# A change to a kernel

A Trainium2 kernel in Tile. Each change is traced through the code before it is run; then its result is given, and at the end why.

## The inputs

From the reference program:

~~~python
D_MODEL = 1024
BATCH = 1
SEQ = 512
DEPTH = 2
DEC_BATCH = 1
DEC_SEQ = 1024
PAST_LEN = 128
N_MIXERS = 2
N_A_LAYERS = (DEPTH + 1) // 2
N_B_LAYERS = DEPTH // 2
A_HEADS = 8
A_Q_LORA = 384
A_KV_LORA = 256
A_NOPE = 128
A_ROPE = 64
A_V = 128
A_WIDTH = A_HEADS * A_V
A_IN = A_Q_LORA + A_KV_LORA + A_ROPE + A_WIDTH
ROPE_THETA = 10000.0
Q_BLOCK = 128
B_WIDTH = 2 * D_MODEL
B_GROUPS = 8
B_GROUP_DIM = B_WIDTH // B_GROUPS
B_CHUNK = 128
B_IN = 3 * B_WIDTH
RMS_EPS = 1e-6
LN_EPS = 1e-5
kernel_name = "hybrid_mla_gmlp_encoder"
_first_inputs = setup_inputs
_narrow_inputs = setup_inputs
~~~

The reference program's inputs, by name, type and shape:

~~~text
x_prompt: float32 [1, 512, 1024]
x_sample: float32 [1, 1024, 1024]
norm_g: float32 [2, 1024]
final_g: float32 [1024]
a_w_in: float32 [1, 1024, 1728]
a_q_norm: float32 [1, 384]
a_kv_norm: float32 [1, 256]
a_w_q_up: float32 [1, 384, 1536]
a_w_kv_up: float32 [1, 256, 2048]
a_w_out: float32 [1, 1024, 1024]
b_w_in: float32 [1, 1024, 6144]
b_ln_g: float32 [1, 2048]
b_ln_b: float32 [1, 2048]
b_w_s: float32 [1, 8, 128, 128]
b_b_s: float32 [1, 8, 128]
b_w_out: float32 [1, 2048, 1024]
~~~

## The kernel

This version passes the check below. Parts that the changes do not touch are left out, as marked.

~~~python
from contextlib import ExitStack
import numpy as np
import concourse.bass as bass
import concourse.tile as tile
from concourse import mybir
from concourse.masks import make_identity
F32 = mybir.dt.float32
F32R = mybir.dt.float32r
AF = mybir.ActivationFunctionType
ALU = mybir.AluOpType
AX = mybir.AxisListType
D = 1024
KD = D // 128
TP, TS = 512, 1024
HEADS = 8
SCALE = float((128 + 64) ** -0.5)
RMS_EPS = 1e-6
LN_EPS = 1e-5
# ... lines 19 to 24 stand in the diff
        self.pos = {k: i for i, k in enumerate(order)}
        self.raw, self.parts = {}, {}
        self.n_dma = self.n_split = 0
# ... lines 28 to 36 stand in the diff
        hi = self.pool.tile([128, 1024], F32R, tag="w_hi", bufs=3, name="w_hi")
        lo = self.pool.tile([128, 1024], F32R, tag="w_lo", bufs=3, name="w_lo")
        self.nc.scalar.copy(hi[:, :n], raw[:, :n])
        self.nc.vector.tensor_tensor(
            out=lo[:, :n], in0=raw[:, :n], in1=hi[:, :n].bitcast(F32), op=ALU.subtract)
        self.parts[self.order[i]] = hi, lo
    def reach(self, keys):
        last = max([self.pos[k] for k in keys], default=-1)
        if last < 0:
            return
        n = len(self.order)
        while self.n_split < min(last + 1 + self.ahead, n) or (
                self.n_dma < min(last + 1 + self.dma_ahead, n)):
            if self.n_dma < n and self.n_dma - self.n_split < 3 and (
                    self.n_dma < last + 1 + self.dma_ahead):
                self._load(self.n_dma)
                self.n_dma += 1
            elif self.n_split < min(last + 1 + self.ahead, n):
# ... lines 55 to 58 left out
    def get(self, key):
        return self.parts[key]
def trunk_kernel(tc, A):
    nc = tc.nc
    pe, act, dve, pool_e = nc.tensor, nc.scalar, nc.vector, nc.gpsimd
    es = ExitStack()
    opened = {}
    def open_pool(name, side="left", **kw):
        es_p = ExitStack()
        p = es_p.enter_context(tc.tile_pool(
            name=name, bufs=1, side=side, reuse_waits="tile", **kw))
        opened[name] = es_p
        return p
    def close_pool(name):
        opened.pop(name).close()
    srcs = {}
    for i in range(14):
        srcs["wa", i] = A["wa"][i]
    for h in range(HEADS):
        srcs["wh", h] = A["wh"][h]
# ... lines 79 to 90 stand in the diff
    prog = []
    def step(fn, *keys):
# ... lines 93 to 99 stand in the diff
        return st["tp"].tile([128, C], dtype, tag="tmp", bufs=5, name=name)
    def mm3(out, terms):
        n = len(terms)
        for i, (lh, ll, rh, rl) in enumerate(terms):
            pe.matmul(out, lh, rh, start=(i == 0), stop=False)
            pe.matmul(out, lh, rl, start=False, stop=False)
            pe.matmul(out, ll, rh, start=False, stop=(i == n - 1))
    def split(hi, lo, src):
        act.copy(hi, src)
        dve.tensor_tensor(out=lo, in0=src, in1=hi.bitcast(F32), op=ALU.subtract)
    def ident4():
        return st["ident"].unsqueeze(1).to_broadcast([128, 4, 128])
    def v4(t):
        return t.rearrange("p (a b) -> p a b", a=4)
    def token_pow(ms, n_feat, eps, n=4):
        dve.tensor_scalar(out=ms[:, :n], in0=ms[:, :n], scalar1=1.0 / n_feat, scalar2=eps,
                          op0=ALU.mult, op1=ALU.add)
        r = st["tp"].tile([128, 4], F32, tag="rstd", bufs=4, name="rstd")
        pool_e.tensor_tensor(out=r[:, :n], in0=ms[:, :n], in1=st["mhalf"][:, :n], op=ALU.pow)
# ... lines 119 to 125 left out
    def ones_mm(parts):
        ps = mm_tile("ps_n")
        pe.matmul(ps, st["onesr"], parts[0], start=True, stop=False)
        pe.matmul(ps, st["onesr"], parts[1], start=False, stop=True)
        return ps
    def norm_r(parts, n_feat, eps=RMS_EPS):
        ps = ones_mm(parts)
        dg = tmp("dg")
# ... lines 134 to 137 left out
    def norm_d(r):
        dg = tmp("dg")
        dve.tensor_tensor(out=v4(dg), in0=ident4(), in1=r.unsqueeze(2).to_broadcast([128, 4, 128]),
                          op=ALU.mult)
        return split_tmp(dg)
    def rstd_of(acc, n_feat, eps=RMS_EPS):
        ps = mm_tile("ps_st")
# ... lines 145 to 149 left out
    def bcast_rstd(r):
        ps = mm_tile("ps_bc")
        for j in range(4):
            pe.matmul(ps[:, ksl(j)], r[:, j:j + 1].to_broadcast([128, 128]),
                      st["ident"], start=True, stop=True)
        return ps
    def sq_acc(acc, src, first, on_dve=False):
        if first:
            s = acc
        elif st["acc_n"] == 4:
            s = st["ap"].tile([128, C], F32, tag="sq", bufs=2, name="sq")
        else:
            s = tmp("sq")
        if on_dve:
            dve.tensor_tensor(out=s, in0=src, in1=src, op=ALU.mult)
        else:
            act.activation(out=s, in_=src, func=AF.Square)
        if not first:
            pool_e.tensor_tensor(out=acc, in0=acc, in1=s, op=ALU.add)
    def vec(i):
        return st["vec"][:, i:i + 1]
    def new_acc():
# ... lines 172 to 178 stand in the diff
        st["ident"] = const.tile([128, 128], F32, name="ident")
        make_identity(nc, st["ident"])
        ones = tmp("ones")
        dve.memset(ones[:, :128], 1.0)
        st["onesr"] = const.tile([128, 128], F32R, name="onesr")
# ... lines 184 to 191 stand in the diff
        act.copy(st["mhalf"], st["mhalf"])
        for g in range(3):
            for k in range(KD):
                st["x1d", g, k] = st["dram"].tile([128, C], F32, name=f"x1_{g}_{k}")
    step(setup)
    def xsrc(b, k, c):
        return A["x" + b][k][:, c * C:(c + 1) * C]
    def ksl(k):
        return slice(k * 128, (k + 1) * 128)
    class AIn:
        def __init__(self, b, n_ch):
            self.b, self.n_ch = b, n_ch
        def open_in(self, side):
            st["ip", self.b] = st["ap"] = open_pool("in" + self.b, side=side)
            st["acc_n"] = 2 * self.n_ch
            for c in range(self.n_ch):
                st["acc", self.b, c] = new_acc()
        def load_split(self, k, c, sq_on_dve=False):
# ... lines 210 to 213 left out
            hi = ip.tile([128, C], F32R, name=f"h_hi{k}_{c}")
            lo = ip.tile([128, C], F32R, name=f"h_lo{k}_{c}")
# ... lines 216 to 229 left out
        def stats2(self, c):
            if self.b == "s":
                bc = bcast_rstd(st.pop(("r0", self.b, c)))
            else:
                bc = ones_mm(st.pop(("n1", self.b, c)))
# ... lines 235 to 237 left out
        def mm(self, f, c):
            wh, wl = st["W"].get(("wa", f))
# ... lines 240 to 242 left out
        def evac(self, f, c):
            b, n_ch = self.b, self.n_ch
            ps = st.pop(("aps", b, f, c))
            rbc = st["rbc", b, c]
            cc = slice(c * C, (c + 1) * C)
            if f < 5:
                if c == 0:
                    st["raw", b, f] = st["gp", b].tile(
                        [128, n_ch * C], F32, tag="g", bufs=8, name="raw")
                raw = st["raw", b, f][:, cc]
                dve.tensor_tensor(out=raw, in0=ps, in1=rbc, op=ALU.mult)
                first = f in (0, 3)
# ... lines 255 to 257 left out
            elif f == 5:
# ... lines 259 to 270 left out
                if c == 0:
                    for nm in ("krh", "krl"):
                        st[nm, b] = st["krp", b].tile([128, n_ch * C], F32R, name=nm)
# ... lines 274 to 289 left out
        def lat2(self, kv, c):
            b = self.b
            bc = (bcast_rstd if b == "s" else ones_mm)(st.pop(("l1", b, kv, c)))
            cc = slice(c * C, (c + 1) * C)
            for f in (3, 4) if kv else (0, 1, 2):
                raw = st["raw", b, f][:, cc]
# ... lines 296 to 300 left out
                hi, lo = st["lat", b, f]
                split(hi[:, cc], lo[:, cc], raw)
    def a_in_s():
        a = AIn("s", 2)
        def begin():
# ... lines 306 to 309 left out
            W = st["W"]
# ... lines 311 to 315 left out
        def mm_part(f, c, ks):
            wh, wl = st["w0"][f]
            ps = st["aps", "s", f, c]
            for k in ks:
                hh, hl = st["h", "s", k, c]
# ... lines 321 to 323 left out
        def k_step(k, c):
            def fn():
                if c == 0:
                    raw = st["W"].pool.tile([128, 384], F32, tag="w_raw", bufs=3, name="w0raw")
                    nc.sync.dma_start(out=raw, in_=A["wa0"][k])
                a.load_split(k, c, sq_on_dve=(c == 0))
                if c == 0:
                    for f in range(3):
                        split(st["w0"][f][0][:, ksl(k)], st["w0"][f][1][:, ksl(k)], raw[:, ksl(f)])
                if c == 1 and k == 0:
                    t = [big_tile(), big_tile()]
                    for f in range(3):
                        st["aps", "s", f, 1] = t[f // 2][:, (f % 2) * C:(f % 2 + 1) * C]
                if c == 0 or k < 4:
                    for f in range(3):
                        mm_part(f, c, [k])
                elif k == 7:
                    for f in range(3):
                        mm_part(f, c, range(4, 8))
# ... lines 343 to 353 left out
        extra = {
# ... lines 355 to 378 left out
        prep = [begin] + [lambda k=k: a.load_split(k, 0) for k in range(KD)]
# ... lines 380 to 384 left out
        extra = {
            0: [lambda: a.stats1(0)],
            2: [lambda: a.stats2(0), begin2] + [lambda f=f: a.evac(f, 0) for f in range(2)],
            5: [lambda: a.lat0(0, 0)],
            6: [lambda: a.lat1(0, 0)],
            7: [lambda: a.lat0(1, 0)],
# ... lines 391 to 393 left out
        steps = []
# ... lines 395 to 402 left out
    def attention(b, n_ch):
        T = n_ch * C
# ... lines 405 to 412 left out
            def fn():
                wh, wl = st["W"].get(("wh", h))
                ps = mm_tile()
                cc = slice(c * C, (c + 1) * C)
                mm3(ps, [(wh[:, ksl(3 + k)], wl[:, ksl(3 + k)],
                          st["lat", b, 3 + k][0][:, cc], st["lat", b, 3 + k][1][:, cc])
                         for k in range(2)])
                if c == 0:
                    st["k", h] = [st["at", b].tile([128, T], F32R, tag="k" + x, bufs=2, name="k" + x)
                                  for x in "hl"]
                split(st["k", h][0][:, cc], st["k", h][1][:, cc], ps)
            return fn, ("wh", h)
        def p_q(h, c):
            def fn():
                wh, wl = st["W"].get(("wh", h))
                ps = mm_tile()
                cc = slice(c * C, (c + 1) * C)
                mm3(ps, [(wh[:, ksl(k)], wl[:, ksl(k)],
                          st["lat", b, k][0][:, cc], st["lat", b, k][1][:, cc])
                         for k in range(3)])
                st["q", h, c] = [st["at", b].tile([128, C], F32R, tag="q" + x, bufs=2, name="q" + x)
                                 for x in "hl"]
                split(st["q", h, c][0], st["q", h, c][1], ps)
# ... lines 436 to 457 left out
                    t = st["at", b].tile([128, C], F32R, tag="qr", bufs=2 + n_ch, name="qr")
# ... lines 459 to 464 left out
        def p_v(p, i):
            def fn():
                wh, wl = st["W"].get(("wp", p))
                ps = mm_tile()
                for e in range(2):
                    tt = ksl(2 * i + e)
                    mm3(ps[:, e * 256:(e + 1) * 256],
                        [(st["lat", b, 3 + k][0][:, tt], st["lat", b, 3 + k][1][:, tt],
                          wh[:, 384 + k * 256:640 + k * 256], wl[:, 384 + k * 256:640 + k * 256])
                         for k in range(2)])
                t = [st["at", b].tile([128, 2, 256], F32R, tag=f"v{x}{i}", bufs=1, name="v" + x)
                     for x in "hl"]
                split(t[0].rearrange("p a b -> p (a b)"), t[1].rearrange("p a b -> p (a b)"), ps)
                st["v", p, i] = t
            return fn, ("wp", p)
        def scores(i):
            h, blk = divmod(i, nb)
# ... lines 482 to 496 left out
        def softmax1(i):
            s = st["s", i]
            sm = st["at", b].tile([128, 4, ns], F32, tag="sm", bufs=4, name="sm")
# ... lines 500 to 503 left out
            pt = st["at", b].tile([128, ns, T], F32, tag="p", bufs=2, name="p")
# ... lines 505 to 508 left out
        def softmax2(i):
            pt, sm = st["p", i]
# ... lines 511 to 523 left out
        def transp_evac(i):
            for j2, ps in enumerate(st.pop(("pst", i))):
                hf, e = (j2, i % 2) if n_ch == 2 else (0, j2)
                if e == 0:
                    st["pt", hf] = [st["at", b].tile([128, 4, 256], F32R, tag=f"pt{x}{hf}", bufs=1,
                                                     name="pt" + x) for x in "hl"]
                hi, lo = (t[:, :, ksl(e)] for t in st["pt", hf])
                split(hi, lo, ps.rearrange("p (a b) -> p a b", a=4))
        def pv(ci):
# ... lines 533 to 544 left out
        first = [(begin,)] + [p_k(0, c) for c in range(n_ch)] + [p_q(0, 0)] + p_qr(0, 0)
# ... lines 546 to 617 left out
    class AOut:
        def __init__(self, b, n_ch, g0):
            self.b, self.n_ch, self.g0 = b, n_ch, g0
        def split_go(self, h, c):
            t = [st["go_pool"].tile([128, C], F32R, name=f"go{x}{h}") for x in "hl"]
            cc = slice(c * C, (c + 1) * C)
            split(t[0], t[1], st["gate", self.b, h][:, cc])
            st["go", self.b, h, c] = t
        def out(self, f, c):
            g = self.g0 + c
            x = tmp("x")
            nc.sync.dma_start(out=x, in_=xsrc(self.b, f, c))
            wh, wl = st["W"].get(("wao", f))
            ps = mm_tile()
            mm3(ps, [(wh[:, ksl(k)], wl[:, ksl(k)], *st["go", self.b, k, c]) for k in range(KD)])
            dve.tensor_tensor(out=x, in0=ps, in1=x, op=ALU.add)
            nc.sync.dma_start(out=st["x1d", g, f], in_=x)
            if f == 0:
                st["acc1", g] = new_acc()
            sq_acc(st["acc1", g], x, f == 0)
        def stats0(self, c):
            g = self.g0 + c
            st["n1", g] = split_tmp(st.pop(("acc1", g)))
# ... lines 641 to 660 stand in the diff
            for j in range(8):
                d = 8 * i + j
                o = ksl(j // 2)
# ... lines 664 to 772 stand in the diff
            st["fr"] = norm_d(norm_r(st.pop("f0"), D))
        def fin2():
# ... lines 775 to 781 stand in the diff
        def half_norm(hf, sq):
            ps = mm_tile("ps_st")
            for j in range(2):
                js = ksl(2 * hf + j)
                pe.matmul(ps[:, j:j + 1], st["acc2", g][:, js], st["one"][:, 0:1],
                          start=True, stop=False)
                pe.matmul(ps[:, j:j + 1], sq[:, ksl(j)], st["one"][:, 0:1], start=False, stop=True)
            ms = ms_tile()
            dve.tensor_copy(ms[:, 0:2], ps[:, 0:2])
            st["hr"] = token_pow(ms, D, RMS_EPS, 2)
        def half_scale(hf):
            r = st.pop("hr")
            ps = mm_tile("ps_bc")
# ... lines 795 to 809 stand in the diff
                pe.matmul(ps, wh[:, ksl(kk)], sh, start=(k == 0), stop=False)
# ... lines 811 to 820 stand in the diff
                    sq_acc(st["acc2", g], y, f == 0)
# ... lines 822 to 828 stand in the diff
                else:
# ... lines 830 to 846 stand in the diff
        return fin0, fin1, fin2
    def steps(lst):
        for s in lst:
            step(*s)
    a_in_s()
    first_s, main_s = attention("s", 2)
    first_p, main_p = attention("p", 1)
    steps(first_s)
    prep_p, mm_p = a_in_p(first_p)
    weave = [(57 + (0 if i == 0 else min(1 + (i - 1) * 6 // 8, 7)), f) for i, f in enumerate(prep_p)]
    main_s(weave, [mm_p[0], mm_p[2]])
    steps(mm_p[1:2] + mm_p[3:])
    out_s, out_p = AOut("s", 2, 0), AOut("p", 1, 2)
    def open_out0():
        close_pool("inp")
        st["go_pool"] = st["ap"] = open_pool("outs0", side="right")
        st["acc_n"] = 2
# ... lines 864 to 866 left out
    def open_out1():
        close_pool("latp")
        st["op"] = open_pool("outp")
        st["go_pool"] = open_pool("outs1")
    step(open_out1)
    for h in range(KD):
        step(lambda h=h: out_s.split_go(h, 1))
    for f in range(KD):
# ... lines 875 to 878 left out
                step(lambda: out_s.stats0(0)) if c == 0 else step(lambda: out_s.stats(0))
            if f == 2 and c == 0:
                step(lambda: st.update(go_pool=st["op"]))
            if f > 1 and c or f > 5:
                step(lambda i=(f - 2 if c else f): out_p.split_go(i, 0))
    def end_out_s():
# ... lines 885 to 891 stand in the diff
            step(lambda: out_s.stats0(1))
# ... lines 893 to 927 stand in the diff
            pass
    seq, live = [], []
    inst = {}
    prog2 = []
    for keys, fn in prog:
        ks = []
        for k in keys:
            if k not in live:
                live.append(k)
                if len(live) > 4:
                    live.pop(0)
                inst[k] = inst.get(k, -1) + 1
                seq.append((k, inst[k]))
            ks.append((k, inst[k]))
        prog2.append((ks, fn))
    order = seq
    for k, i in seq:
        srcs[k, i] = srcs[k]
    for keys, fn in prog2:
        if "W" in st:
            W = st["W"]
# ... lines 949 to 963 left out
def _layout(I):
    def kp(w):
        return w.reshape(-1, 128, w.shape[-1]).transpose(1, 0, 2)
    def flat(a):
        return a.reshape(a.shape[:-2] + (-1,))
    A = {}
    A["xs"] = I["x_sample"][0].T.reshape(KD, 128, TS)
    A["xp"] = I["x_prompt"][0].T.reshape(KD, 128, TP)
    wi = I["a_w_in"][0]
    kr = wi[:, 640:704]
    wi = np.concatenate([wi[:, :640], kr, kr, wi[:, 704:]], 1)
    A["wa0"] = np.ascontiguousarray(kp(wi[:, :384]).transpose(1, 0, 2))
    A["wa"] = np.stack([flat(kp(wi[:, f * 128:(f + 1) * 128])) for f in range(14)])
    wq = I["a_w_q_up"][0].reshape(384, HEADS, 192)
    wkv = I["a_w_kv_up"][0].reshape(256, HEADS, 256)
    A["wh"] = np.stack([np.concatenate([flat(kp(wq[:, h, :128])), flat(kp(wkv[:, h, :128]))], -1)
                        for h in range(HEADS)])
    A["wp"] = np.stack([np.concatenate(
        [flat(kp(wq[:, 2 * p:2 * p + 2, 128:].reshape(384, 128))),
         flat(kp(wkv[:, 2 * p:2 * p + 2, 128:].reshape(256, 256)))], -1)
        for p in range(HEADS // 2)])
# ... lines 985 to 995 stand in the diff
        for f in range(8)])
    A["wst"] = I["b_w_s"][0].transpose(2, 0, 1)
    A["bs"] = I["b_b_s"][0].reshape(1, 1024)
    A["vec"] = np.concatenate([v.reshape(-1, 128).T for v in (
        I["norm_g"][0], I["norm_g"][1], I["final_g"], I["a_q_norm"][0], I["a_kv_norm"][0],
        I["b_ln_g"][0], I["b_ln_b"][0])], 1)
    A["cos"], A["sin"] = _tables()
    return {k: np.ascontiguousarray(v) for k, v in A.items()}
def kernel(**inputs):
    import concourse.bacc as bacc
    from concourse.bass_utils import run_bass_kernel_spmd
    arrays = _layout({k: np.asarray(v) for k, v in inputs.items()})
    nc = bacc.Bacc("TRN2", target_bir_lowering=False, num_devices=1)
    A = {k: nc.dram_tensor(k, a.shape, mybir.dt.from_np(a.dtype), kind="ExternalInput").ap()
         for k, a in arrays.items()}
    A["y"] = nc.dram_tensor("y", (KD, 128, TS + TP), F32, kind="ExternalOutput").ap()
    with tile.TileContext(nc) as tc:
        trunk_kernel(tc, A)
# ... lines 1014 to 1016 left out
~~~

## The check

Each version is built for the chip and then run in the instruction-level simulator with its race detector on. The run must end, and the outputs must be finite and agree with the reference within bounds. A version can fail by a data race, a semaphore race, a deadlock, NaN or inf, wrong values, a read of memory that it has not written, or a refusal by the build. The simulator fills memory that was never written with NaN and refuses most reads of bytes that still belong to an earlier tile. Tile gives a tile its slot at its first write; tiles of one tag take their slots in the order in which the code first writes them, while other ready work may be reordered; a deadlock over slots is found when the kernel is built. The race detector takes semaphore waits and drains, with what follows from them, as order. Queue order serves between TensorE's matmuls and transposes, except in the row-tile case below; on another engine it does not order a compute instruction's write after an earlier compute instruction's read, whatever the distance. It also counts as data races, when nothing orders them, two engines on one PSUM bank and 32-partition quadrant, reads included; two matmuls from different row tiles of one tiling mode into one bank and quadrant; and two Pool instructions in which different Q7 cores both read or both write the same 16 partitions, the cores being counted from each operand's start partition. A wait on an engine's compute instruction covers its earlier compute instructions. Most reads of SBUF or PSUM bytes last written under another tensor's name are refused, padding included.

## Change 1, to the kernel above

~~~diff
--- before.py
+++ after.py
@@ -19,6 +19,11 @@
 C = 512
 V_NG0, V_NG1, V_FG, V_QG, V_KVG, V_LG, V_LB = 0, 8, 16, 24, 27, 29, 45
 N_VEC = 61
+H = 384
+LEFT = ("A11", "A12", "S2", "S1", "S3", "S4", "A22")
+BANK = "XYXZXZX"
+PV = 28
+N_BW = (2 * PV + 16 * 7) // 2
 class Weights:
     def __init__(self, nc, pool, srcs, order, ahead, dma_ahead):
         self.nc, self.pool, self.srcs, self.order = nc, pool, srcs, order
@@ -28,9 +33,12 @@
         self.ahead, self.dma_ahead = ahead, dma_ahead
     def _load(self, i):
         src = self.srcs[self.order[i]]
-        n = src.shape[-1]
+        parts = src() if callable(src) else [src]
         t = self.pool.tile([128, 1024], F32, tag="w_raw", bufs=3, name="w_raw")
-        self.nc.sync.dma_start(out=t[:, :n], in_=src)
+        n = 0
+        for a in parts:
+            self.nc.sync.dma_start(out=t[:, n:n + a.shape[-1]], in_=a)
+            n += a.shape[-1]
         self.raw[i] = t, n
     def _split(self, i):
         raw, n = self.raw.pop(i)
@@ -79,12 +87,9 @@
         srcs["wao", h] = A["wao"][h]
     for p in range(HEADS // 2):
         srcs["wp", p] = A["wp"][p]
-    for d in range(16):
-        srcs["wbu", d] = A["wbu"][d]
-        srcs["wbg", d] = A["wbg"][d]
-    for c in range(4):
-        for u in range(4):
-            srcs["wbv", c, u] = A["wbv"][c, u]
+    for G in range(2):
+        for n in range(N_BW):
+            srcs["bw", G, n] = lambda n=n: bw_src(n)
     for f in range(8):
         for u in range(2):
             srcs["wbo", f, u] = srcs["wbo2", f, u] = A["wbo"][f, u]
@@ -93,7 +98,7 @@
         prog.append((keys, fn))
     st = {}
     def mm_tile(name="mm"):
-        return st["ps"].tile([128, C], F32, tag="mm", bufs=4, name=name)
+        return st["ps"].tile([128, C], F32, tag=st["mm"], bufs=4, name=name)
     def big_tile(name="big"):
         return st["ps"].tile([128, 2 * C], F32, tag="big", bufs=2, name=name)
     def tmp(name="tmp", dtype=F32):
@@ -172,7 +177,7 @@
         return st["ap"].tile([128, C], F32, tag="acc", bufs=st["acc_n"], name="acc")
     def setup():
         st["W"] = Weights(nc, open_pool("w", side="right"), srcs, order, 1, 3)
-        st["ps"] = open_pool("psum", space=bass.MemoryType.PSUM)
+        st["ps"], st["mm"] = open_pool("psum", space=bass.MemoryType.PSUM), "mm"
         const = open_pool("const")
         st["tp"] = open_pool("tmp")
         st["dram"] = open_pool("dram", space=bass.MemoryType.DRAM)
@@ -184,8 +189,9 @@
         act.copy(st["onesr"], ones[:, :128])
         st["one"] = const.tile([128, 2], F32, name="one")
         dve.memset(st["one"], 1.0)
-        st["mhalf"] = const.tile([128, 4], F32, name="mhalf")
+        st["mhalf"] = const.tile([128, 6], F32, name="mhalf")
         dve.memset(st["mhalf"], -0.5)
+        st["r1"] = const.tile([128, 12], F32, name="r1")
         st["vec"] = const.tile([128, N_VEC], F32, name="vec")
         nc.sync.dma_start(out=st["vec"], in_=A["vec"])
         st["const"] = const
@@ -641,20 +647,32 @@
         def stats(self, c):
             g = self.g0 + c
             r = norm_r(st.pop(("n1", g)), D)
-            keep = st["const"].tile([128, 4], F32, name=f"r1_{g}")
-            pool_e.tensor_copy(keep, r)
-            st["r1", g] = keep
+            pool_e.tensor_copy(st["r1"][:, 4 * g:4 * g + 4], r)
     def b_setup():
         bp = st["b2"] = open_pool("b2", side="right")
         st["wsT"] = bp.tile([128, 8, 128], F32, name="wsT")
         nc.sync.dma_start(out=st["wsT"], in_=A["wst"])
         st["R"] = bp.tile([128, 16, 128], F32, name="R")
-        st["ones"] = bp.tile([128, 128], F32, name="ones")
-        dve.memset(st["ones"], 1.0)
+        st["h2a"] = open_pool("h2a", side="right")
+        st["ws"] = open_pool("ws", side="right")
+        st["hq"] = open_pool("hq", side="right")
+        dp = st["dram"]
+        for vu in range(2):
+            st["Sv", vu] = dp.tile([128, 4, 4, C], F32, name=f"sv{vu}")
+        for i in range(16):
+            st["Su", i] = dp.tile([128, 4, C], F32, name=f"su{i}")
+        for G in range(2):
+            st["v2d", G] = dp.tile([128, 6, 2048], F32, name=f"v2d{G}")
+            for d in range(16):
+                st["sd", G, d] = dp.tile([128, 2 * H], F32, name=f"sd{G}_{d}")
+            for k in range(4):
+                st["gbd", G, k] = dp.tile([128, 3 * H], F32, name=f"gbd{G}_{k}")
     def b_bias(i):
         def fn():
             rs = mm_tile("rs")
-            pe.matmul(rs, st["ones"], st["wsT"][:, i * 4:(i + 1) * 4, :].rearrange("p a b -> p (a b)"),
+            ones = tmp("ones")[:, :128]
+            dve.memset(ones, 1.0)
+            pe.matmul(rs, ones, st["wsT"][:, i * 4:(i + 1) * 4, :].rearrange("p a b -> p (a b)"),
                       start=True, stop=True)
             bs = tmp("bs")
             nc.sync.dma_start(out=bs, in_=A["bs"][:, i * C:(i + 1) * C].to_broadcast([128, C]))
@@ -664,109 +682,264 @@
                 dve.scalar_tensor_tensor(out=st["R"][:, d, :], in0=rs[:, o], scalar=vec(V_LB + d),
                                          in1=bs[:, o], op0=ALU.mult, op1=ALU.add)
         return fn
-    def b_prep(g):
-        def start0():
-            st["n2"] = norm_d(st["r1", g])
-        def start():
-            bc = ones_mm(st.pop("n2"))
-            t = st["b2"].tile([128, C], F32, tag="rbc", bufs=1, name="rbc")
-            act.copy(t, bc)
-            st["rbc1"] = t
+    def w_sums(u):
+        def fn():
+            raw = st["ws"].tile([128, 4, C], F32, tag="ws_raw", bufs=1, name="ws_raw")
+            sm = st["ws"].tile([128, 4, C], F32, tag="ws_sum", bufs=1, name="ws_sum")
+            if u < 8:
+                vu, kt = divmod(u, 4)
+                src, dst = A["wv"][vu][:, :, kt, :], st["Sv", vu][:, :, kt, :]
+            else:
+                src, dst = A["wug"][u - 8], st["Su", u - 8]
+            nc.sync.dma_start(out=raw, in_=src)
+            for o, a, b, op in ((sm[:, 1], raw[:, 2], raw[:, 3], ALU.add),
+                                (sm[:, 0], sm[:, 1], raw[:, 0], ALU.subtract),
+                                (sm[:, 2], raw[:, 0], raw[:, 2], ALU.subtract),
+                                (sm[:, 3], raw[:, 1], sm[:, 0], ALU.subtract)):
+                dve.tensor_tensor(out=o, in0=a, in1=b, op=op)
+            nc.sync.dma_start(out=dst, in_=sm)
+        return fn
+    def bw_piece(q):
+        at = {"A11": (0, 0), "A12": (0, 1), "A22": (0, 3),
+              "S2": (1, 0), "S1": (1, 1), "S3": (1, 2), "S4": (1, 3)}
+        if q < 2 * PV:
+            vu, j = divmod(q, PV)
+            i, kt = divmod(j, 4)
+            s, blk = at[LEFT[i]]
+            t = st["Sv", vu] if s else A["wv"][vu]
+            return (s, vu), t.rearrange("p a b c -> p (a b c)"), blk * 4 + kt
+        n, i = divmod(q - 2 * PV, 7)
+        s, blk = at[LEFT[i]]
+        t = st["Su", n] if s else A["wug"][n]
+        return (s, 2 + n), t.rearrange("p a b -> p (a b)"), blk
+    def bw_src(n):
+        (a, ta, i), (b, tb, j) = bw_piece(2 * n), bw_piece(2 * n + 1)
+        if a == b and j == i + 1:
+            return [ta[:, i * C:(j + 1) * C]]
+        return [ta[:, i * C:(i + 1) * C], tb[:, j * C:(j + 1) * C]]
+    def bw_parts(G, q):
+        hi, lo = st["W"].get(("bw", G, q // 2))
+        o = slice(q % 2 * C, q % 2 * C + C)
+        return hi[:, o], lo[:, o]
+    def b_prep(G):
+        def rb0(h):
+            def fn():
+                dg = tmp("dg")[:, :H]
+                r = st["r1"][:, 6 * G + 3 * h:6 * G + 3 * h + 3]
+                dve.tensor_tensor(out=dg.rearrange("p (a b) -> p a b", a=3),
+                                  in0=st["ident"].unsqueeze(1).to_broadcast([128, 3, 128]),
+                                  in1=r.unsqueeze(2).to_broadcast([128, 3, 128]), op=ALU.mult)
+                t = tmp("sh", F32R), tmp("sl", F32R)
+                split(t[0][:, :H], t[1][:, :H], dg)
+                st["n2", h] = t
+            return fn
+        def rb1(h):
+            def fn():
+                a, b = st.pop(("n2", h))
+                ps = mm_tile("ps_n")
+                pe.matmul(ps[:, :H], st["onesr"], a[:, :H], start=True, stop=False)
+                pe.matmul(ps[:, :H], st["onesr"], b[:, :H], start=False, stop=True)
+                if h == 0:
+                    st["rbc1"] = st["hq"].tile([128, 2 * H], F32, tag="rbc", bufs=1, name="rbc")
+                act.copy(st["rbc1"][:, h * H:(h + 1) * H], ps[:, :H])
+            return fn
         def one(k):
             def fn():
-                x = tmp("x1")
-                nc.sync.dma_start(out=x, in_=st["x1d", g, k])
-                dve.scalar_tensor_tensor(out=x, in0=x, scalar=vec(V_NG1 + k), in1=st["rbc1"],
-                                         op0=ALU.mult, op1=ALU.mult)
-                hl = [st["b2"].tile([128, C], F32R, tag=f"h2{e}{k}", bufs=1, name="h2" + e)
+                Q = st["hq"].tile([128, 7, H], F32, tag="hQ", bufs=1, name="hQ")
+                for j in range(2):
+                    x = st["hq"].tile([128, 2 * H], F32, tag="hx", bufs=1, name="hx")
+                    t0 = 2 * H * G
+                    while t0 < 2 * H * (G + 1):
+                        g, o = divmod(t0, C)
+                        n = min(C - o, 2 * H * (G + 1) - t0)
+                        nc.sync.dma_start(out=x[:, t0 - 2 * H * G:t0 - 2 * H * G + n],
+                                          in_=st["x1d", g, k + 4 * j][:, o:o + n])
+                        t0 += n
+                    dve.scalar_tensor_tensor(
+                        out=Q[:, j:j + 5:4, :], in0=x.rearrange("p (a b) -> p a b", a=2),
+                        scalar=vec(V_NG1 + k + 4 * j),
+                        in1=st["rbc1"].rearrange("p (a b) -> p a b", a=2),
+                        op0=ALU.mult, op1=ALU.mult)
+                for o, a, b in ((3, 4, 0), (2, 5, 3), (4, 5, 4), (6, 1, 2)):
+                    dve.tensor_tensor(out=Q[:, o, :], in0=Q[:, a, :], in1=Q[:, b, :], op=ALU.subtract)
+                nc.sync.dma_start(out=st["gbd", G, k], in_=Q[:, 4:7, :].rearrange("p a b -> p (a b)"))
+                hl = [st["h2a"].tile([128, 4 * H], F32R, tag=f"ga{e}{k}", bufs=1, name="ga" + e)
+                      for e in "hl"]
+                split(hl[0], hl[1], Q[:, 0:4, :].rearrange("p a b -> p (a b)"))
+                st["ga", k] = hl
+            return fn
+        return [rb0(0), rb0(1), rb1(0), rb1(1)] + [one(k) for k in range(4)]
+    def b_prep2(G):
+        def one(k):
+            def fn():
+                x = st["h2b"].tile([128, 3 * H], F32, tag="gbx", bufs=1, name="gbx")
+                nc.sync.dma_start(out=x, in_=st["gbd", G, k])
+                hl = [st["h2b"].tile([128, 3 * H], F32R, tag=f"gb{e}{k}", bufs=1, name="gb" + e)
                       for e in "hl"]
                 split(hl[0], hl[1], x)
-                st["h2", k] = hl
+                st["gb", k] = hl
             return fn
-        return [start0, start] + [one(k) for k in range(KD)]
-    def b_v(g):
-        def evac(fc, tt, ps):
-            if fc == 0:
-                st["v2", tt] = st["vp"].tile([128, 2048], F32, tag="v2", bufs=4, name="v2")
-                st["bn", tt] = st["vp"].tile([128, 4, 6], F32, tag="bn", bufs=4, name="bn")
-            v = st["v2", tt][:, fc * C:(fc + 1) * C]
-            act.activation(out=v, in_=ps, func=AF.Gelu)
-            dve.bn_stats(out=st["bn", tt][:, fc, :], in_=v)
+        return [one(k) for k in range(4)]
+    def right(i, k, o=slice(0, H)):
+        t, j = (st["ga", k], i) if i < 4 else (st["gb", k], i - 4)
+        return [a[:, j * H + o.start:j * H + o.stop] for a in t]
+    def bank(role):
+        return st["ps"].tile([128, C], F32, tag="x" if role == "X" else "y", bufs=4, name=role)
+    def chain3(ps, lhs, rhs, first, last):
+        (lh, ll), (rh, rl) = lhs, rhs
+        pe.matmul(ps, lh, rh, start=first, stop=False, skip_group_check=True)
+        pe.matmul(ps, lh, rl, start=False, stop=False, skip_group_check=True)
+        pe.matmul(ps, ll, rh, start=False, stop=last, skip_group_check=True)
+    def gather(i, ps, keep, new, n, sink):
+        X, Y, Z = (ps.get(r) for r in "XYZ")
+        def held(src):
+            t = new("t")[:, :n]
+            act.copy(t, src[:, :n])
+            return t
+        if i == 0:
+            keep["t1"] = held(X)
+        elif i == 1:
+            sink(0, 0, keep.pop("t1"), Y[:, :n])
+        elif i == 2:
+            keep["t2"] = held(X)
+        elif i == 3:
+            keep["t5"] = held(Z)
+        elif i == 4:
+            sink(1, 1, keep.pop("t5"), X[:, :n])
+        elif i == 5:
+            sink(0, 1, keep.pop("t2"), Z[:, :n])
+        else:
+            sink(1, 0, None, X[:, :n])
+    def b_v(G):
         out = []
-        for fc in range(4):
-            for u in range(4):
-                def fn(fc=fc, u=u):
-                    wh, wl = st["W"].get(("wbv", fc, u))
-                    if u == 0:
-                        if fc % 2:
-                            st["vps"] = [mm_tile() for _ in range(4)]
-                        else:
-                            b2 = [big_tile() for _ in range(2)]
-                            st["vps"] = [b2[i // 2][:, (i % 2) * C:(i % 2 + 1) * C] for i in range(4)]
-                    for tt in range(4):
-                        for kk in range(2):
-                            k = 2 * u + kk
-                            w = slice(kk * C, (kk + 1) * C)
-                            hh, hl = st["h2", k]
-                            ps = st["vps"][tt]
-                            pe.matmul(ps, hh[:, ksl(tt)], wh[:, w], start=(k == 0), stop=False)
-                            pe.matmul(ps, hh[:, ksl(tt)], wl[:, w], start=False, stop=False)
-                            pe.matmul(ps, hl[:, ksl(tt)], wh[:, w], start=False, stop=(k == 7))
-                    if u == 3:
-                        for tt in range(4):
-                            evac(fc, tt, st["vps"][tt])
-                out.append((fn, ("wbv", fc, u)))
+        for vu in range(2):
+            banks = [{} for _ in range(3)]
+            keeps = [{} for _ in range(3)]
+            def sink_of(j, vu=vu):
+                def sink(fi, th, held, ps):
+                    tt, fc = 3 * th + j, 2 * vu + fi
+                    if ("bn", tt) not in st:
+                        st["bn", tt] = st["pv"].tile([128, 4, 6], F32, tag=f"bn{tt}", bufs=1, name="bn")
+                    c = st["pv"].tile([128, C], F32, tag="c", bufs=5, name="c")
+                    if held is not None:
+                        dve.tensor_tensor(out=c, in0=ps, in1=held, op=ALU.add)
+                        ps = c
+                    act.activation(out=c, in_=ps, func=AF.Gelu)
+                    dve.bn_stats(out=st["bn", tt][:, fc, :], in_=c)
+                    nc.sync.dma_start(out=st["v2d", G][:, tt, fc * C:(fc + 1) * C], in_=c)
+                return sink
+            def new(_):
+                return st["pv"].tile([128, C], F32, tag="t", bufs=4, name="t")
+            for i in range(7):
+                for k in range(4):
+                    q = vu * PV + 4 * i + k
+                    def fn(i=i, k=k, q=q, banks=banks, keeps=keeps, sink_of=sink_of, new=new):
+                        w = bw_parts(G, q)
+                        for j in range(3):
+                            if k == 0 and i in (0, 1, 3):
+                                banks[j][BANK[i]] = bank(BANK[i])
+                            chain3(banks[j][BANK[i]], right(i, k, ksl(j)), w,
+                                   k == 0 and i in (0, 1, 3), k == 3)
+                        if k == 3:
+                            for j in range(3):
+                                gather(i, banks[j], keeps[j], new, C, sink_of(j))
+                    out.append((fn, ("bw", G, q // 2)))
         def norm():
-            mv = st["vp"].tile([128, 4, 4], F32, tag="mv", bufs=1, name="mv")
-            for tt in range(4):
-                dve.bn_aggr(out=mv[:, tt, 0:2], in_=st["bn", tt].rearrange("p a b -> p (a b)"))
+            mv = st["mv"] = st["b2"].tile([128, 6, 4], F32, tag="mv", bufs=1, name="mv")
+            for tt in range(6):
+                dve.bn_aggr(out=mv[:, tt, 0:2], in_=st.pop(("bn", tt)).rearrange("p a b -> p (a b)"))
             dve.tensor_scalar(out=mv[:, :, 2], in0=mv[:, :, 1], scalar1=LN_EPS, scalar2=None, op0=ALU.add)
             pool_e.tensor_tensor(out=mv[:, :, 3], in0=mv[:, :, 2], in1=st["mhalf"], op=ALU.pow)
-            for tt in range(4):
-                v = st["v2", tt]
-                dve.tensor_scalar(out=v, in0=v, scalar1=mv[:, tt, 0:1], scalar2=mv[:, tt, 3:4],
-                                  op0=ALU.subtract, op1=ALU.mult)
         out.append((norm,))
         return out
-    def b_ug(g):
-        for pair in range(8):
-            ds = (2 * pair, 2 * pair + 1)
-            for nm, func in (("wbu", AF.Gelu), ("wbg", AF.Silu)):
-                for d in ds:
-                    def fn(d=d, nm=nm):
-                        wh, wl = st["W"].get((nm, d))
-                        ps = mm_tile()
-                        mm3(ps, [(wh[:, ksl(k)], wl[:, ksl(k)], *st["h2", k]) for k in range(KD)])
-                        st["ug", nm, d] = ps
-                    step(fn, (nm, d))
-                def ev(ds=ds, nm=nm, func=func):
-                    for d in ds:
-                        t = st["b3"].tile([128, C], F32, tag="ug", bufs=4, name="ug")
-                        act.activation(out=t, in_=st.pop(("ug", nm, d)), func=func)
-                        st["uge", nm, d] = t
-                step(ev)
-            def sp(ds=ds):
-                for d in ds:
-                    ps = big_tile("sv")
-                    for tt in range(4):
-                        pe.matmul(ps[:, ksl(tt)], st["v2", tt][:, ksl(d)], st["wsT"][:, d // 2, :],
+    def b_ug(G):
+        def load_v(p):
+            def fn():
+                v = st["pu"].tile([128, 6, 256], F32, tag="vin", bufs=2, name="vin")
+                nc.sync.dma_start(out=v, in_=st["v2d", G][:, :, p * 256:(p + 1) * 256])
+                for tt in range(6):
+                    dve.tensor_scalar(out=v[:, tt, :], in0=v[:, tt, :], scalar1=st["mv"][:, tt, 0:1],
+                                      scalar2=st["mv"][:, tt, 3:4], op0=ALU.subtract, op1=ALU.mult)
+                st["vin", p] = v
+            return fn
+        def new(_):
+            return st["pu"].tile([128, H], F32, tag="t", bufs=4, name="t")
+        def unit(n, func, outs):
+            banks, keep = {}, {}
+            def sink(fi, th, held, ps):
+                o = outs[fi]
+                part = o[:, th * H:(th + 1) * H]
+                if held is not None:
+                    dve.tensor_tensor(out=part, in0=ps, in1=held, op=ALU.add)
+                    if (fi, th) == (0, 1):
+                        act.activation(out=o, in_=o, func=func)
+                    elif fi:
+                        act.activation(out=part, in_=part, func=func)
+                else:
+                    act.activation(out=part, in_=ps, func=func)
+            for i in range(7):
+                q = 2 * PV + 7 * n + i
+                def fn(i=i, q=q):
+                    wh, wl = bw_parts(G, q)
+                    if i == 0:
+                        for _ in range(2):
+                            outs.append(st["pu"].tile([128, 2 * H], F32, tag="uo", bufs=6, name="uo"))
+                    if i in (0, 1, 3):
+                        banks[BANK[i]] = bank(BANK[i])
+                    for k in range(4):
+                        chain3(banks[BANK[i]][:, :H], (wh[:, ksl(k)], wl[:, ksl(k)]), right(i, k),
+                               k == 0 and i in (0, 1, 3), k == 3)
+                    gather(i, banks, keep, new, H, sink)
+                step(fn, ("bw", G, q // 2))
+        def mix(p, u, e):
+            def fn():
+                d = 2 * p + e
+                sv = st["pu"].tile([128, 2 * H], F32, tag="sv", bufs=2, name="sv")
+                for h in range(2):
+                    ps = bank("sv")
+                    for j in range(3):
+                        pe.matmul(ps[:, ksl(j)], st["vin", p][:, 3 * h + j, ksl(e)], st["wsT"][:, p, :],
                                   start=True, stop=True)
-                    sv = tmp("sv")
                     dve.scalar_tensor_tensor(
-                        out=sv.rearrange("p (a b) -> p a b", a=4),
-                        in0=ps[:, :C].rearrange("p (a b) -> p a b", a=4),
+                        out=sv[:, h * H:(h + 1) * H].rearrange("p (a b) -> p a b", a=3),
+                        in0=ps[:, :H].rearrange("p (a b) -> p a b", a=3),
                         scalar=vec(V_LG + d),
-                        in1=st["R"][:, d:d + 1, :].to_broadcast([128, 4, 128]),
+                        in1=st["R"][:, d:d + 1, :].to_broadcast([128, 3, 128]),
                         op0=ALU.mult, op1=ALU.add)
-                    dve.tensor_tensor(out=sv, in0=sv, in1=st.pop(("uge", "wbu", d)), op=ALU.mult)
-                    dve.tensor_tensor(out=sv, in0=sv, in1=st.pop(("uge", "wbg", d)), op=ALU.mult)
-                    hl = [st["b3"].tile([128, C], F32R, tag=f"s{e}{d}", bufs=1, name="s" + e)
-                          for e in "hl"]
-                    split(hl[0], hl[1], sv)
-                    st["sf", d] = hl
-            step(sp)
+                dve.tensor_tensor(out=u[e], in0=sv, in1=u[e], op=ALU.mult)
+            return fn
+        def end(p, u, g):
+            def fn():
+                for e in range(2):
+                    dve.tensor_tensor(out=u[e], in0=u[e], in1=g[e], op=ALU.mult)
+                    nc.sync.dma_start(out=st["sd", G, 2 * p + e], in_=u[e])
+            return fn
+        step(load_v(0))
+        for p in range(8):
+            u, g = [], []
+            unit(2 * p, AF.Gelu, u)
+            if p < 7:
+                step(load_v(p + 1))
+            for e in range(2):
+                step(mix(p, u, e))
+            unit(2 * p + 1, AF.Silu, g)
+            step(end(p, u, g))
+    def s_load(g, d):
+        def fn():
+            x = tmp("s")
+            t0 = g * C
+            while t0 < (g + 1) * C:
+                G, o = divmod(t0, 2 * H)
+                n = min(2 * H - o, (g + 1) * C - t0)
+                nc.sync.dma_start(out=x[:, t0 - g * C:t0 - g * C + n], in_=st["sd", G, d][:, o:o + n])
+                t0 += n
+            hl = [st["po"].tile([128, C], F32R, tag=f"s{e}{d}", bufs=1, name="s" + e) for e in "hl"]
+            split(hl[0], hl[1], x)
+            st["sf", d] = hl
+        return fn
     def b_out(g, extra, last):
-        H = C // 2
+        HC = C // 2
+        ys = {}
         def fin0():
             st["f0"] = split_tmp(st.pop(("acc2", g)))
         def fin1():
@@ -775,7 +948,7 @@
             scale_out(ones_mm(st.pop("fr")), slice(0, C))
         def scale_out(bc, o):
             for f in range(KD):
-                y = st["y", f // 4][:, f % 4, o]
+                y = ys[f // 4][:, f % 4, o]
                 dve.scalar_tensor_tensor(out=y, in0=y, scalar=vec(V_FG + f), in1=bc,
                                          op0=ALU.mult, op1=ALU.mult)
                 nc.sync.dma_start(out=A["y"][f][:, g * C + o.start:g * C + o.stop], in_=y)
@@ -795,15 +968,15 @@
             for j in range(2):
                 pe.matmul(ps[:, ksl(j)], r[:, j:j + 1].to_broadcast([128, 128]),
                           st["ident"], start=True, stop=True)
-            scale_out(ps[:, :H], slice(hf * H, hf * H + H))
+            scale_out(ps[:, :HC], slice(hf * HC, hf * HC + HC))
         def out(f, u, key, o):
             n = o.stop - o.start
             wh, wl = st["W"].get(key)
             if u == 0:
-                st["ops"] = mm_tile()
-                st["xr"] = tmp("xr")
-                nc.sync.dma_start(out=st["xr"][:, :n], in_=st["x1d", g, f][:, o])
-            ps = st["ops"][:, :n]
+                st["ops", f] = mm_tile()
+                st["xr", f] = tmp("xr")
+                nc.sync.dma_start(out=st["xr", f][:, :n], in_=st["x1d", g, f][:, o])
+            ps = st["ops", f][:, :n]
             for kk in range(KD):
                 k = 8 * u + kk
                 sh, sl = (t[:, o] for t in st["sf", k])
@@ -811,10 +984,10 @@
                 pe.matmul(ps, wh[:, ksl(kk)], sl, start=False, stop=False)
                 pe.matmul(ps, wl[:, ksl(kk)], sh, start=False, stop=(k == 15))
             if u == 1:
-                if ("y", f // 4) not in st or f % 4 == 0 and o.start == 0:
-                    st["y", f // 4] = st["vp"].tile([128, 4, C], F32, tag="v2", bufs=4, name="y")
-                y = st["y", f // 4][:, f % 4, o]
-                dve.tensor_tensor(out=y, in0=ps, in1=st["xr"][:, :n], op=ALU.add)
+                if f // 4 not in ys:
+                    ys[f // 4] = st["po"].tile([128, 4, C], F32, tag="y", bufs=min(g, 1) * 2 + 2, name="y")
+                y = ys[f // 4][:, f % 4, o]
+                dve.tensor_tensor(out=y, in0=ps, in1=st["xr", f][:, :n], op=ALU.add)
                 if f == 0:
                     st["acc2", g] = new_acc()
                 if n == C:
@@ -822,7 +995,7 @@
                     return
                 sq = tmp("sq")[:, :n]
                 act.activation(out=sq, in_=y, func=AF.Square)
-                hf = o.start // H
+                hf = o.start // HC
                 if (f, hf) in ((6, 0), (7, 1)):
                     a = st["acc2", g][:, o]
                     pool_e.tensor_tensor(out=a, in0=a, in1=sq, op=ALU.add)
@@ -830,17 +1003,18 @@
                     st["hsq"] = sq
         todo = [(f, "wbo", slice(0, C)) for f in range(KD)]
         if last:
-            lo, hi = slice(0, H), slice(H, C)
+            lo, hi = slice(0, HC), slice(HC, C)
             todo[6:] = [(6, "wbo", lo), (7, "wbo", lo), (7, "wbo", hi), (6, "wbo2", hi)]
-        for i, (f, nm, o) in enumerate(todo):
-            for u in range(2):
+        todo = [(i, *t, u) for i, t in enumerate(todo) for u in range(2)]
+        todo[1], todo[2] = todo[2], todo[1]
+        for i, f, nm, o, u in todo:
                 key = (nm, f, u)
                 step(lambda a=(f, u, key, o): out(*a), key)
                 if i == 8:
                     step((lambda: half_norm(0, st["hsq"])) if u == 0 else lambda: half_scale(0))
-            for e in extra[:1 if i < 2 else 2]:
-                step(e)
-            extra = extra[1 if i < 2 else 2:]
+                for e in extra[:1]:
+                    step(e)
+                extra = extra[1:]
         if last:
             step(lambda: half_norm(1, st["hsq"]))
             step(lambda: half_scale(1))
@@ -885,7 +1059,7 @@
         close_pool("outs1")
         st["ap"] = st["op"]
     step(end_out_s)
-    prep = [b_setup] + b_prep(0) + [b_bias(0), b_bias(1)]
+    prep = [b_setup] + b_prep(0) + [w_sums(i) for i in range(4)] + [b_bias(0), b_bias(1)]
     for f in range(KD):
         step(lambda f=f: out_p.out(f, 0), ("wao", f))
         if f == 0:
@@ -893,35 +1067,65 @@
         if f == 1:
             step(lambda: out_s.stats(1))
             step(lambda: (close_pool("outs0"), close_pool("gates")))
-        for _ in range(2 if f else 0):
+        for _ in range(3 if f else 0):
             if prep:
                 step(prep.pop(0))
-    def open_v():
-        st["vp"] = open_pool("v", side="right")
-    step(open_v)
-    v0 = b_v(0)
     for f in prep:
         step(f)
-    steps(v0[:2])
     step(lambda: out_p.stats0(0))
-    steps(v0[2:3])
     step(lambda: out_p.stats(0))
-    steps(v0[3:])
-    def open_b3():
+    def open_b():
+        close_pool("hq")
         close_pool("outp")
         close_pool("gatep")
-        st["b3"] = st["ap"] = open_pool("b3")
-        st["acc_n"] = 2
-    step(open_b3)
-    for g in range(3):
-        if g:
-            v = b_v(g)
-            for i in range(3):
-                steps(v[i:i + 1])
-                step(fin[i])
-            steps(v[3:])
-        b_ug(g)
-        fin = b_out(g, b_prep(g + 1) if g < 2 else [], g == 2)
+        close_pool("psum")
+        st["ps"], st["mm"] = open_pool("psumb", space=bass.MemoryType.PSUM), "y"
+    def open_in():
+        st["h2b"] = open_pool("h2b", side="right")
+        st["pv"] = open_pool("pv")
+    def open_ug():
+        close_pool("pv")
+        st["pu"] = open_pool("pu")
+    def open_out(G):
+        close_pool("pu")
+        close_pool("h2b")
+        if G == 0:
+            close_pool("ws")
+        st["po"] = st["ap"] = open_pool("po")
+        st["acc_n"] = 1 + G
+        if G == 0:
+            st["hq"] = open_pool("hq2", side="right")
+    def close_out():
+        close_pool("hq2")
+        close_pool("po")
+    step(open_b)
+    todo_w = list(range(4, 24))
+    for G in range(2):
+        step(open_in)
+        v, prep2 = b_v(G), b_prep2(G)
+        for i, s in enumerate(v):
+            step(*s)
+            if i % 4 == 3 and prep2:
+                step(prep2.pop(0))
+            if G == 0 and i % 4 == 1 and todo_w:
+                step(w_sums(todo_w.pop(0)))
+        step(open_ug)
+        ug0 = len(prog)
+        b_ug(G)
+        if G == 0:
+            at = ug0 + 6
+            for u in todo_w:
+                prog.insert(at, ((), w_sums(u)))
+                at += 12
+        step(lambda G=G: open_out(G))
+        for g in ((0,), (1, 2))[G]:
+            for d in range(16):
+                step(s_load(g, d))
+            fin = b_out(g, b_prep(1) if g == 0 else (list(fin) if g == 2 else []), g == 2)
+            if g == 0:
+                for f in fin:
+                    step(f)
+                step(close_out)
     order = []
     for keys, _ in prog:
         for k in keys:
@@ -985,11 +1189,12 @@
     wo = I["a_w_out"][0]
     A["wao"] = np.stack([flat(kp(wo[:, f * 128:(f + 1) * 128])) for f in range(8)])
     wb = I["b_w_in"][0]
-    A["wbu"] = np.stack([flat(kp(wb[:, d * 128:(d + 1) * 128])) for d in range(16)])
-    A["wbg"] = np.stack([flat(kp(wb[:, 4096 + d * 128:4096 + (d + 1) * 128])) for d in range(16)])
-    A["wbv"] = np.stack([np.stack([
-        flat(kp(wb[u * 256:(u + 1) * 256, 2048 + c * C:2048 + (c + 1) * C])) for u in range(4)])
-        for c in range(4)])
+    def blocks(w):
+        n = w.shape[-1] // 2
+        return w.reshape(2, 4, 128, 2, n).transpose(2, 3, 0, 1, 4).reshape(128, 4, 4, n)
+    A["wv"] = np.stack([blocks(wb[:, 2048 + c * 1024:2048 + (c + 1) * 1024]) for c in range(2)])
+    A["wug"] = np.stack([flat(blocks(wb[:, c + p * 256:c + (p + 1) * 256]))
+                         for p in range(8) for c in (0, 4096)])
     wo = I["b_w_out"][0]
     A["wbo"] = np.stack([np.stack([
         flat(kp(wo[u * 1024:(u + 1) * 1024, f * 128:(f + 1) * 128])) for u in range(2)])
~~~

### Trace

1. Hunks in order.
- Constants: `H = 384`, `LEFT`, `BANK`, `PV = 28`, `N_BW` = (56+112)/2 = 84.
- `_load`: source may be a list, several DMAs into one `w_raw`.
- `srcs`: `("bw", G, n)` replaces wbu/wbg/wbv.
- `mm_tile`: tag from `st["mm"]`.
- `setup`: `mhalf` [128,6], `r1` [128,12].
- `stats`: writes `r1` columns.
- `b_setup`: pools h2a, ws, hq and DRAM tiles Sv, Su, v2d, sd, gbd. `b_bias`: `ones` becomes a tmp.
- `w_sums`, `bw_*`, `b_prep`, `b_prep2`, `gather`, `b_v`, `b_ug`, `s_load`: a seven-product 2x2 block multiplication over token groups of 768.
- `b_out`: `ys`, per-f `ops`/`xr`, swapped steps.
- Driver: psum becomes psumb (tags x and y), new pool lifetimes.
- `_layout`: `wv`, `wug`.

2. Do the weight blocks match? `blocks` gives [p, fh, kh, kt, n], so blk = 2·fh+kh: raw 0..3 = A11, A12, A21, A22. `w_sums`: sm1 = A21+A22 = S1; sm0 = S1−A11 = S2; sm2 = A11−A21 = S3; sm3 = A12−S2 = S4. The `at` table names blocks 1, 0, 2, 3 for these. They agree.

3. Token side. `Q[:, j:j+5:4, :]` fills 0,4 (j=0) and 1,5 (j=1): Q0=B11, Q4=B12, Q1=B21, Q5=B22. Then Q3=B12−B11, Q2=B22−Q3, Q4=B22−B12, Q6=B21−Q2; Q3 reads Q4 before its overwrite. `right` maps i=0..6 to Q0..Q6.

4. Products with `BANK = "XYXZXZX"`. i=0: X=P1, copied. i=1: Y=A12·B21, so P1+Y=C11. i=2: X+=S2·T2, copied as t2. i=3: Z=S1·T1, copied as t5. i=4: X+=S3·T3, plus t5 = C22. i=5: Z+=S4·B22, plus t2 = C12. i=6: X+=A22·(B21−T2) = C21. The standard identities hold. Only i in (0,1,3) pass `start`, so later chains meet set bits and add; the PSUM page allows a synchronised read in mid-group.

5. Piece indices. q=0..55 for v; `divmod(j, 4)` gives product and kt, matching `vu * PV + 4 * i + k`. Unit n starts at 56+7n; the last q is 56+111=167, key 83 < 84. A pair across two units differs in `(s, 2+n)` and takes two DMAs. `wug` index 2p / 2p+1 matches Gelu / Silu at columns 0 / 4096.

6. Are sums in DRAM before the prefetch reads them? `reach` loads up to four keys beyond the current one. Sv0 is first needed at key 4, loaded at key 0; the prep list is 15 long and 3·7=21 pops empty it, so `w_sums(0..3)` are earlier. Sv1 is needed at key 28/2+4=18, loaded at key 14, step 28; `w_sums(4..7)` sit at steps 1,5,9,13. Steps 17..53 give units 8..17, that is Su0..Su9. Su10..Su15 go in before original b_ug steps 6,17,28,39,50,61; unit 10 begins at step 1+5·18=91. No load precedes its writer.

7. Token splits. G=0: x1d g=0 [0:512], g=1 [0:256]. G=1: g=1 [256:512], g=2 [0:512]. `s_load` g=1: sd G=0 [512:768], then G=1 [0:256]; g=2: [256:768]. `r1` columns 0..5 come from g=0,1; `stats(1)` is traced ahead of the first prep step, and `out_p.stats(0)` ahead of `b_prep(1)`.

8. `gb` first read: v step 16 (i=4,k=0). `b_prep2` steps follow v steps 3,7,11,15. Ready in time.

9. Slot cycle in `b_v`? Tag t has 4 slots; t2 takes three and t5_0 the fourth. t5_1 needs t5_0's release, which is the add of X_0 and t5_0 at i=4. The i=4 matmuls depend on X copies already made, on weights and on the `gb` tiles, not on t5_1; Z_1's next matmul is at i=5. No cycle. Tag y: Y×3, Z_0, then Z_1 takes Y_0's bank after its sink. Tag x: the next vu's second bank waits for the i=6 sink of the first. These progress.

10. Slot cycle on tmp, 5 slots, in `b_out(0)`? Order: xr0; dg,sh,sl; xr1; dg,sh,sl. At the second sh, the holders are xr0, sh0, sl0, xr1, dg1: full. Can anything release? `out(0,u1)` reads xr0 and writes y and acc in po, with no new tmp; `rb1(0)` reads sh0/sl0 and needs only a y bank and rbc. Neither depends on sh1, and ready work may be scheduled ahead, so a slot frees. In g=2 the fin steps need dg, sh, sl beside xr0 and xr1: exactly 5.

11. b_ug: uo 6 slots hold u(2), g(2) and the next u(2); `end(p)` frees four. Activation over whole `o` runs at (0,1), after (0,0) has written its half. `mix` uses `vin` tile 3h+j, columns ksl(e), `wsT[:, p]`, with d//2=p. `bn` gets all four fc.

12. Pools. Right: w, b2, h2a, ws, hq; hq closes first, h2b goes above ws, and closing h2b then ws keeps stack order; hq2 is closed before the second h2b. Left: pv, pu, po in turn. PSUM: x 4 + y 4 banks = 8, after psum closes.

13. Space in bytes. const 512+512+32+32+64+256=1408; tmp 10240 plus rstd 128 plus ms (definition left out) taken as 128: together 11904. Right base: w 36864, b2 12384, h2a 49152 = 98400.
- b_ug G=0: + ws 16384 + h2b 41472 + pu 43008 + 11904 = 211168.
- po G=0: 65536+16384+2048, hq2 16896: 98400+11904+83968+16896 = 211168.
- po G=1: 65536+32768+4096=102400: 212704.
The limit is about 208 KiB, about 212,800. It fits by roughly 100 bytes, provided ms is small as `ms[:, :n]` suggests.

14. Operands. Pool touches only SBUF (`r1`, `mv`, `mhalf` [128,6] against `mv[:, :, 3]`, six wide). DVE adds take one PSUM input plus an SBUF one. Matmul widths are 384 or 512, one bank each. Casting splits are on ACT and DVE, not in DMAs.

15. b_out: `ys` per call; G=1 has 4 y slots for g=1 and g=2, so the fin steps of g=1 still find theirs. acc slots: 1 for G=0, 2 for G=1. `st["ops", f]` separates the two open groups. i==8 remains (7, hi).

16. Weighing. No certain fault was found. The remaining risk is the margin of roughly 100 bytes and the tight tmp queue, with rounding from the block scheme a lesser one. The riskiest new access is the prefetched read of Sv/Su through `bw_src`, closed by `if G == 0 and i % 4 == 1 and todo_w` and the inserts at `ug0 + 6`. The forecast is a pass.

Verdict before the run: it passes the check (chance of passing: 77 in 100).

### Result

The version passed the check. It also gave the right result on a Trainium2 chip.

## Why change 1 passed

A near version read memory that it had not written, or went out of bounds:

~~~text
RuntimeError: Attempt to read data for sbuf tensor y_16697 (id: 2322) accessed memory that's potentially conflicting with
  - y_16044 (line 987, 
~~~

From that version to this one:

~~~diff
--- before.py
+++ after.py
@@ -940,4 +940,5 @@
     def b_out(g, extra, last):
         HC = C // 2
+        ys = {}
         def fin0():
             st["f0"] = split_tmp(st.pop(("acc2", g)))
@@ -948,5 +949,5 @@
         def scale_out(bc, o):
             for f in range(KD):
-                y = st["y", f // 4][:, f % 4, o]
+                y = ys[f // 4][:, f % 4, o]
                 dve.scalar_tensor_tensor(out=y, in0=y, scalar=vec(V_FG + f), in1=bc,
                                          op0=ALU.mult, op1=ALU.mult)
@@ -984,7 +985,7 @@
                 pe.matmul(ps, wl[:, ksl(kk)], sh, start=False, stop=(k == 15))
             if u == 1:
-                if ("y", f // 4) not in st or f % 4 == 0 and o.start == 0:
-                    st["y", f // 4] = st["po"].tile([128, 4, C], F32, tag="y", bufs=2, name="y")
-                y = st["y", f // 4][:, f % 4, o]
+                if f // 4 not in ys:
+                    ys[f // 4] = st["po"].tile([128, 4, C], F32, tag="y", bufs=min(g, 1) * 2 + 2, name="y")
+                y = ys[f // 4][:, f % 4, o]
                 dve.tensor_tensor(out=y, in0=ps, in1=st["xr", f][:, :n], op=ALU.add)
                 if f == 0:
~~~

The place at issue is the weave of group g=1's final scaling into g=2's `b_out`. Its extras run one per step. With `todo[1], todo[2] = todo[2], todo[1]` the traced steps begin: f=0 u=0, `fin0`, f=1 u=0, `fin1`, f=0 u=1, `fin2`. The third output step makes g=2's first y tile before g=1's `fin2` reads g=1's results.

In the near version that step rebinds `st["y", f // 4]`, because f=0 with `o.start == 0` meets the condition. For its first four f, `scale_out` of g=1 then reads g=2's new tile, in which only f=0 has been written. With `bufs=2` the slot last held an older y. The message fits: a read of `y_16697` meets bytes belonging to `y_16044`. That these are g=2's and g=1's tiles is likely; the message does not name the groups.

Here `ys = {}` is made per call, and `scale_out` reads `ys[f // 4]`, so g=1's handles survive. `bufs=min(g, 1) * 2 + 2` gives 4 slots for g=1 and g=2, enough for both pairs. Whether `ys` with 2 slots would pass was not run. The rule about another tile's bytes comes from the checker and its message; the stale handle comes from the code.

The trace in hindsight. Step 15 decided it: "`ys` per call; G=1 has 4 y slots for g=1 and g=2". A false statement, without effect on the verdict: step 14 says "Matmul widths are 384 or 512", but the matmuls of `mix` and `half_scale` are 128 wide, those of the half steps of `out` in `b_out` 256, and those of `half_norm` 1; each still stays in one bank. Recounted: the last q, 167, with key 83, unit 10 at step 91, and the totals 211168 and 212704 against about 212,800, leaving roughly 100 bytes. Step 16 ranked the `bw_src` prefetch as riskiest, while the near version failed at the access of step 15. Step 13 guessed 128 bytes for `ms`, step 6 leaned on the left-out end of the weight loop, and step 10 on left-out lines of `norm_r` and `split_tmp`. The pass settles space, slot cycles in tmp, t, x and y, and the rounding of the block scheme.

To carry over. When a finishing step of one group is woven into the next group's loop, list the traced order and check that each handle it reads is not rebound before it, and count the slots for both groups' live tiles.
